# A change to a kernel

A Trainium2 kernel in Tile for eight cores. Each change is traced through the code before it is run; then its result is given, and at the end why.

## The reference

~~~python
import jax, jax.numpy as jnp
from jax import lax
import numpy as np
D_MODEL = 1024
BATCH = 1
SEQ = 512
DEPTH = 2
CHUNK = 64
N_MIXERS = 2
FOX_HEADS = 16
FOX_HEAD_DIM = D_MODEL // FOX_HEADS
FOX_Q_BLOCK = 128
FOX_IN = 3 * D_MODEL + FOX_HEADS
GLA_HEADS = 4
GLA_KEY_DIM = D_MODEL // 2
GLA_VAL_DIM = D_MODEL
GLA_DK = GLA_KEY_DIM // GLA_HEADS
GLA_DV = GLA_VAL_DIM // GLA_HEADS
GLA_GATE_RANK = 16
GLA_GATE_TAU = 16.0
GLA_IN = 2 * GLA_KEY_DIM + GLA_VAL_DIM + GLA_GATE_RANK + GLA_VAL_DIM
D_FF = 4 * D_MODEL
EPS = 1e-6
N_FOX_LAYERS = (DEPTH + 1) // 2
N_GLA_LAYERS = DEPTH // 2
kernel_name = 'fox_gla_hybrid_trunk'
def rms_norm(x, g):
    xf = x.astype(jnp.float32)
    y = xf * lax.rsqrt(jnp.mean(xf * xf, axis=-1, keepdims=True) + EPS)
    return (y * g.astype(jnp.float32)).astype(x.dtype)
def fox_mixer(h, w_in, b_f, w_out):
    B, S, _ = h.shape
    H, HD, QB = FOX_HEADS, FOX_HEAD_DIM, FOX_Q_BLOCK
    proj = h @ w_in
    q, k, v, f_logit = jnp.split(proj, [D_MODEL, 2 * D_MODEL, 3 * D_MODEL], axis=-1)
    q = q.reshape(B, S, H, HD)
    k = k.reshape(B, S, H, HD)
    v = v.reshape(B, S, H, HD)
    log_f = jax.nn.log_sigmoid((f_logit + b_f).astype(jnp.float32))
    c = jnp.cumsum(log_f, axis=1).transpose(0, 2, 1)
    nqb = S // QB
    q_blocks = q.reshape(B, nqb, QB, H, HD).transpose(1, 0, 3, 2, 4)
    cq_blocks = c.reshape(B, H, nqb, QB).transpose(2, 0, 1, 3)
    t_blocks = jnp.arange(S).reshape(nqb, QB)
    k_pos = jnp.arange(S)
    scale = HD ** -0.5
    def block(args):
        qb, cqb, tb = args
        logits = jnp.einsum('bhqd,bshd->bhqs', qb, k).astype(jnp.float32) * scale
        logits = logits + cqb[..., :, None] - c[:, :, None, :]
        mask = k_pos[None, :] <= tb[:, None]
        logits = jnp.where(mask, logits, -jnp.inf)
        p = jax.nn.softmax(logits, axis=-1)
        return jnp.einsum('bhqs,bshd->bqhd', p.astype(v.dtype), v)
    o = lax.map(block, (q_blocks, cq_blocks, t_blocks))
    o = o.transpose(1, 0, 2, 3, 4).reshape(B, S, D_MODEL)
    return o @ w_out
def gla_mixer(h, w_in, w_gate_up, b_gate, g_norm, w_out):
    B, S, _ = h.shape
    H, DK, DV, C = GLA_HEADS, GLA_DK, GLA_DV, CHUNK
    n = S // C
    proj = h @ w_in
    splits = [GLA_KEY_DIM, 2 * GLA_KEY_DIM, 2 * GLA_KEY_DIM + GLA_VAL_DIM,
              2 * GLA_KEY_DIM + GLA_VAL_DIM + GLA_GATE_RANK]
    q, k, v, z_lr, r = jnp.split(proj, splits, axis=-1)
    g = jax.nn.log_sigmoid((z_lr @ w_gate_up + b_gate).astype(jnp.float32)) / GLA_GATE_TAU
    def to_chunks(t, d):
        return t.astype(jnp.float32).reshape(B, n, C, H, d).transpose(1, 0, 3, 2, 4)
    qc = to_chunks(q, DK) * (DK ** -0.5)
    kc = to_chunks(k, DK)
    vc = to_chunks(v, DV)
    bc = jnp.cumsum(to_chunks(g, DK), axis=3)
    causal = jnp.tril(jnp.ones((C, C), dtype=bool))
    def step(state, inp):
        qj, kj, vj, bj = inp
        diff = bj[:, :, :, None, :] - bj[:, :, None, :, :]
        decay = jnp.exp(jnp.where(causal[:, :, None], diff, -jnp.inf))
        attn = jnp.einsum('bhtk,bhsk,bhtsk->bhts', qj, kj, decay)
        o = jnp.einsum('bhts,bhsv->bhtv', attn, vj) + \
            jnp.einsum('bhtk,bhkv->bhtv', qj * jnp.exp(bj), state)
        b_last = bj[:, :, -1, :]
        k_dec = kj * jnp.exp(b_last[:, :, None, :] - bj)
        state = state * jnp.exp(b_last)[..., None] + jnp.einsum('bhsk,bhsv->bhkv', k_dec, vj)
        return state, o
    state0 = jnp.zeros((B, H, DK, DV), jnp.float32)
    _, o = lax.scan(step, state0, (qc, kc, vc, bc))
    o = o.transpose(1, 0, 3, 2, 4).reshape(B, S, H, DV)
    o = o * lax.rsqrt(jnp.mean(o * o, axis=-1, keepdims=True) + EPS) * g_norm.astype(jnp.float32)
    o = o * jax.nn.silu(r.astype(jnp.float32)).reshape(B, S, H, DV)
    return o.reshape(B, S, D_MODEL).astype(h.dtype) @ w_out
def sqrelu_mlp(h, w_up, w_down):
    return jnp.square(jax.nn.relu(h @ w_up)) @ w_down
def setup_float32(seed: int = 0) -> dict:
    key = jax.random.key(0)
    ks = jax.random.split(key, 14)
    D = D_MODEL
    nrm = jax.random.normal
    x = nrm(ks[0], (BATCH, SEQ, D), jnp.float32)
    fox_w_in = nrm(ks[1], (N_FOX_LAYERS, D, FOX_IN), jnp.float32) * D ** -0.5
    fox_b_f = jax.random.uniform(ks[2], (N_FOX_LAYERS, FOX_HEADS), jnp.float32, 0.0, 3.0)
    fox_w_out = nrm(ks[3], (N_FOX_LAYERS, D, D), jnp.float32) * D ** -0.5
    gla_w_in = nrm(ks[4], (N_GLA_LAYERS, D, GLA_IN), jnp.float32) * D ** -0.5
    gla_w_gate_up = nrm(ks[5], (N_GLA_LAYERS, GLA_GATE_RANK, GLA_KEY_DIM), jnp.float32) * GLA_GATE_RANK ** -0.5
    gla_b_gate = 0.1 * nrm(ks[6], (N_GLA_LAYERS, GLA_KEY_DIM), jnp.float32)
    gla_norm_g = 1.0 + 0.05 * nrm(ks[7], (N_GLA_LAYERS, GLA_DV), jnp.float32)
    gla_w_out = nrm(ks[8], (N_GLA_LAYERS, GLA_VAL_DIM, D), jnp.float32) * GLA_VAL_DIM ** -0.5
    mlp_w_up = nrm(ks[9], (DEPTH, D, D_FF), jnp.float32) * D ** -0.5
    mlp_w_down = nrm(ks[10], (DEPTH, D_FF, D), jnp.float32) * D_FF ** -0.5
    norm_mix_g = 1.0 + 0.05 * nrm(ks[11], (DEPTH, D), jnp.float32)
    norm_mlp_g = 1.0 + 0.05 * nrm(ks[12], (DEPTH, D), jnp.float32)
    norm_final_g = 1.0 + 0.05 * nrm(ks[13], (D,), jnp.float32)
    return {'x': x, 'fox_w_in': fox_w_in, 'fox_b_f': fox_b_f, 'fox_w_out': fox_w_out,
            'gla_w_in': gla_w_in, 'gla_w_gate_up': gla_w_gate_up, 'gla_b_gate': gla_b_gate,
            'gla_norm_g': gla_norm_g, 'gla_w_out': gla_w_out,
            'mlp_w_up': mlp_w_up, 'mlp_w_down': mlp_w_down,
            'norm_mix_g': norm_mix_g, 'norm_mlp_g': norm_mlp_g, 'norm_final_g': norm_final_g}
def reference_float32(x, fox_w_in, fox_b_f, fox_w_out, gla_w_in, gla_w_gate_up, gla_b_gate,
              gla_norm_g, gla_w_out, mlp_w_up, mlp_w_down, norm_mix_g, norm_mlp_g,
              norm_final_g):
    h = x
    for i in range(DEPTH):
        j = i // N_MIXERS
        hn = rms_norm(h, norm_mix_g[i])
        if i % N_MIXERS == 0:
            h = h + fox_mixer(hn, fox_w_in[j], fox_b_f[j], fox_w_out[j])
        else:
            h = h + gla_mixer(hn, gla_w_in[j], gla_w_gate_up[j], gla_b_gate[j],
                              gla_norm_g[j], gla_w_out[j])
        h = h + sqrelu_mlp(rms_norm(h, norm_mlp_g[i]), mlp_w_up[i], mlp_w_down[i])
    return rms_norm(h, norm_final_g)
_drawn_inputs = setup_float32
def setup_float32(seed=0):
    import zlib
    import numpy as np
    out = dict(_drawn_inputs(seed))
    spreads = {}
    factors = {'gla_b_gate': 2.983, 'gla_norm_g': 3.142}
    for name, (base, spread) in spreads.items():
        noise = np.random.default_rng([zlib.crc32(name.encode()), seed]).standard_normal(out[name].shape)
        drawn = base * np.exp(spread * noise) if base else spread * noise
        out[name] = __import__('jax').numpy.asarray(drawn.astype(out[name].dtype))
    for name, factor in factors.items():
        out[name] = (out[name] * factor).astype(out[name].dtype)
    return out
def setup_inputs():
    return {k: jnp.asarray(v).astype(jnp.bfloat16) for k, v in setup_float32(0).items()}
def reference(**inputs):
    out = reference_float32(**{k: v.astype(jnp.float32) for k, v in inputs.items()})
    return jax.tree.map(lambda v: v.astype(jnp.bfloat16), out)
~~~

## The kernel

This version passes the check below. Parts that the changes do not touch are left out, as marked.

~~~python
import numpy as np
from concourse import mybir
import concourse.bass as bass
AF = mybir.ActivationFunctionType
OP = mybir.AluOpType
AX = mybir.AxisListType
BF = mybir.dt.bfloat16
F32 = mybir.dt.float32
U16 = mybir.dt.uint16
D = 1024
KT = 8
NCH = 4
T = 128
TC = 16
EPS = 1e-6
NEG = -1.0e30
ALL = ("core_a", "core_b", "hbm")
INF = 1e9
def input_shard_spec():
    return {
        "fox_b_f": (None, ALL),
        "fox_w_out": (None, ALL, None),
        "gla_w_gate_up": (None, None, ("core_a", "core_b")),
        "gla_b_gate": (None, ("core_a", "core_b")),
        "gla_norm_g": (None, "hbm"),
        "gla_w_out": (None, ALL, None),
# ... lines 27 to 29 left out
def _const_table():
    p = np.arange(128)[:, None]
    f = np.arange(128)[None, :]
    ident = (p == f).astype(np.float32)
    mqk = np.where(f <= p, 0.0, NEG).astype(np.float32)
    mkq = np.where(p <= f, 0.0, NEG).astype(np.float32)
    gmask = ((f >= p) & (f // 64 == p // 64)).astype(np.float32)
    pair = ((p % 16 == f % 16) & (p // 32 == f // 32)).astype(np.float32)
    stack = (p % 16 == np.arange(16)[None, :]).astype(np.float32)
# ... lines 39 to 43 left out
    tab = np.ascontiguousarray(np.concatenate([ident, stack, nm, mqk, mkq, pair, gmask], axis=1))
    return (tab.view(np.uint32) >> 16).astype(np.uint16)
class _Op:
    def __init__(self, alts, out, ins, after=None):
        self.alts, self.out, self.ins, self.after = alts, out, ins, after
# ... lines 49 to 53 left out
def _cost(eng, meth, out, ins):
    n = max([_n(out)] + ([_n(ins[0])] if meth == "tensor_reduce" else []))
# ... lines 56 to 62 left out
class _Eng:
    def __init__(self, name, eng):
        self.name, self.eng = name, eng
    def __getattr__(self, meth):
        def call(*a, **k):
            aps = [v for v in list(a) + list(k.values()) if hasattr(v, "tensor")]
            fn = getattr(self.eng, meth)
            out = aps[0]
            ins = aps[1:]
            return _Op([(self.name, lambda: fn(*a, **k), _cost(self.name, meth, out, ins))], out, ins)
# ... lines 73 to 76 left out
class _Wait:
    def __init__(self, flag):
        self.flag = flag
# ... lines 80 to 82 left out
class _Sched:
    def __init__(self, psum):
        self.clk = {e: 0.5 for e in ("pe", "act", "dve", "pool", "sp")}
        self.ready, self.used, self.owner = {}, {}, {}
        self.flags, self.live = set(), []
# ... lines 88 to 101 left out
    def est1(self, alt, op):
        eng = alt[0]
        t = self.clk[eng]
        for a in op.ins:
# ... lines 106 to 112 left out
    def est(self, item):
        if isinstance(item, _Wait):
            return -1.0 if item.flag in self.flags else INF
# ... lines 116 to 119 left out
            for a in item.need:
                t = max(t, self.dep("pe", a))
            return t
        if isinstance(item, list):
            return max(self.est1(o.alts[0], o) for o in item)
        return min(self.est1(a, item) for a in item.alts)
    def emit(self, op):
        alt = min(op.alts, key=lambda a: self.est1(a, op) + a[2])
        eng, fn, cost = alt
        if eng == "pe" and self.clk["pe"] < 6.0:
            cost *= 1.6
# ... lines 131 to 137 stand in the diff
        if op.after is not None:
            self.dma = max(self.dma, e + 0.25) + 0.73
            e = self.dma + op.after
            self.owner[k] = "dma"
        else:
            self.owner[k] = eng
        self.ready[k] = max(e, self.ready.get(k, 0.0))
    def free(self, *tiles):
        for t in tiles:
            k = t[:].tensor.name
            b = self.held.pop(k)
            self.banks[b] = max(self.used.get(k, {"x": 0.0}).values()) + 0.15
    def do(self, item):
        if isinstance(item, _Wait):
# ... lines 152 to 182 left out
def kernel(tc, ins, outs):
    nc = tc.nc
    ET = mybir.EngineType
    with tc.manual_schedule(engines={ET.PE, ET.Activation, ET.DVE, ET.Pool, ET.SP}):
        _body(tc, nc, ins, outs)
def _body(tc, nc, ins, outs):
    out = outs[0]
    x = ins["x"]
    pe, dve, act, sp, pool = nc.tensor, nc.vector, nc.scalar, nc.sync, nc.gpsimd
    P_, V_, A_, G_ = _Eng("pe", pe), _Eng("dve", dve), _Eng("act", act), _Eng("pool", pool)
    SYNC = mybir.DependencyInfo(mybir.DependencyClass.Sync, mybir.DependencyReason.DATA)
# ... lines 194 to 197 left out
    def mul(o, i, s):
        n = _n(o)
        more = [s] if hasattr(s, "tensor") else []
        return _Op([("act", lambda: act.mul(o, i, s), 0.075 + n * 0.00083),
                    ("dve", lambda: dve.tensor_scalar(o, i, s, None, OP.mult), 0.07 + n * 0.00104)], o, [i] + more)
# ... lines 203 to 209 left out
    E_ = _Either()
    tab = _const_table()
    NTAB = tab.shape[1]
    tab_d = nc.inline_tensor(tab, name="ctab")
    NA = 146
    sb = tc.sbuf_pool(name="sb", bufs=1)
    ps = tc.psum_pool(name="ps", bufs=1)
    with sb as sb, ps as ps:
        sd = _Sched(ps)
        def bank(shape, dt, name, *need):
            return _Bank(shape, dt, name, list(need))
        xs = sb.tile([T, D], BF, name="xs")
        sp.dma_start(out=xs[:], in_=x[0, 0:T, :])
        pid = sp.partition_id()
        act.preload_act_table_set("natural_log_exp_and_others")
        ctab = sb.tile([128, NTAB], U16, name="ctab_sb")
        act.dma_start(out=ctab[:, 0:NA], in_=tab_d[:, 0:NA])
        gl = sb.tile([16, 128], BF, name="gl")
        act.dma_start(out=gl[:], in_=ins["norm_mix_g"].rearrange("l (k p) -> (l k) p", p=128))
        wi = ins["fox_w_in"]
        wfq = [sb.tile([128, KT, 128], BF, name=f"wfq{j}") for j in range(3)]
        wfr = sb.tile([128, KT, 2], BF, name="wfr")
        xo = sb.tile([TC, NCH, D], BF, name="xo")
        def load_fox(j):
            sp.dma_start(out=wfq[j][:], in_=wi[0, :, bass.ds(pid * 128 + j * D, 128)].rearrange("(k p) c -> p k c", p=128))
        load_fox(2)
        sp.dma_start(out=xo[:], in_=x[0].rearrange("(c r t) d -> r t c d", c=NCH, t=TC)[bass.ds(pid, 1), :, :, :].squeeze(0))
        load_fox(0)
        load_fox(1)
        sp.dma_start(out=wfr[:], in_=wi[0, :, bass.ds(pid * 2 + 3 * D, 2)].rearrange("(k p) c -> p k c", p=128))
        bf2 = sb.tile([1, 2], BF, name="bf2")
        sp.dma_start(out=bf2[:], in_=ins["fox_b_f"][:, :])
        sp.dma_start(out=ctab[:, NA:], in_=tab_d[:, NA:])
        glb = sb.tile([25, 128], BF, name="glb")
        sp.dma_start(out=glb[0:16, :], in_=ins["norm_mlp_g"].rearrange("l (k p) -> (l k) p", p=128))
# ... lines 245 to 252 stand in the diff
                paced.append(d)
            if t:
                sd.ready[dst.tensor.name] = t
        wfo = sb.tile([128, D], BF, name="wfo")
        load(wfo[:], ins["fox_w_out"][0, :, :], 12.0)
# ... lines 258 to 270 stand in the diff
        wz = sb.tile([128, KT, 16], BF, name="wz")
# ... lines 272 to 288 stand in the diff
        mkq = cb16(NA + 128, 128)
        pairm = cb16(NA + 256, 128)
        gmask = sb.tile([128, 128], U16, name="gmask")
        rst = sb.tile([128, 128], F32, name="rst")
        onesb = sb.tile([128, 128], BF, name="onesb")
        onesf = sb.tile([128, 128], F32, name="onesf")
        epst = sb.tile([128, 1], F32, name="epst")
        wfp = sb.tile([128, KT, 128], BF, name="wfp")
        bfr = sb.tile([1, 128], BF, name="bfr")
        qa = [[sb.tile([128, T], BF, name=f"qa{h}{c}") for c in range(NCH)] for h in range(2)]
        ka = [[sb.tile([128, T], BF, name=f"ka{h}{c}") for c in range(NCH)] for h in range(2)]
        vx = [sb.tile([128, 3, 64], BF, name=f"vx{c}") for c in range(NCH)]
        mz = [sb.tile([128, 128], BF, name=f"mz{c}") for c in range(NCH)]
        at = [sb.tile([128, 128], BF, name=f"at{c}") for c in range(NCH)]
        kz = [sb.tile([128, 2, 128], BF, name=f"kz{c}") for c in range(NCH)]
        fc = [sb.tile([128, T], F32, name=f"fc{c}") for c in range(NCH)]
        gT = sb.tile([128, 16], F32, name="gT")
        gT2 = sb.tile([128, 25], F32, name="gT2")
        fb = sb.tile([128, 2], F32, name="fb")
        gb = sb.tile([128, 1], F32, name="gb")
        wc = sb.tile([128, KT, 128], BF, name="wc")
        wzT = sb.tile([16, KT, 128], BF, name="wzT")
        S = sb.tile([128, 128], F32, name="S")
# ... lines 312 to 318 stand in the diff
        hn0 = sb.tile([128, KT, T], BF, name="hn0")
        hres = [sb.tile([128, KT, TC], F32, name=f"h{c}") for c in range(NCH)]
        PW = 1026
        parts, recvs, mys, alls = {}, {}, {}, {}
        for b in range(4):
            for c in range(NCH):
                recvs[b, c] = recvs[0, c] if b == 3 else sb.tile([128, PW if b == 2 else D], BF, name=f"recv{b}{c}")
        for b in range(5):
            for c in range(0 if b else 1, NCH):
                mys[b, c] = sb.tile([128, KT, TC], BF, name=f"my{b}{c}")
                alls[b, c] = sb.tile([128, KT, 128] if b == 4 else [128, 8, KT, TC], BF, name=f"all{b}{c}")
        so = [t[:] for (b, c), t in recvs.items() if b < 3] + [t[:] for t in alls.values()]
        GCOL = {1: (gT2, 0), 2: (gT, 8), 3: (gT2, 8), 4: (gT2, 16)}
        for c in range(NCH):
            for h, (b, mb) in enumerate(((64, 96), (96, 64))):
# ... lines 334 to 338 left out
            pool.memset(F(mz[c][:]), 0.0)
# ... lines 340 to 346 left out
        with tc.collective(replica_groups=[list(range(8))], shared_outs=so, sems=36) as cc:
            sems = list(cc.sems)
            def xchg(dst, src, **kw):
                def fire():
                    s = sems.pop(0)
                    inc = cc.remote_dma_broadcast_einops(dst, src, remote_sem=s, **kw)
                    cc.wait_inc(s, inc, acquire=[dst])
                return _Op([("pool", fire, 0.1)], dst, [src], after=0.35)
            def setup():
                pw = yield bank([128, T], F32, "pw")
                while sd.clk["pe"] < 9.0:
                    yield P_.matmul(pw[:], onesb[:], onesb[:], start=True, stop=True)
                sd.free(pw)
            def gains():
                pgl = yield bank([128, 16], BF, "pgl", gl[:])
                yield P_.transpose(pgl[:], gl[:], ident[0:16, 0:16])
# ... lines 363 to 369 stand in the diff
                pbf = yield bank([128, 1], F32, "pbf", bfr[:])
                yield P_.matmul(pbf[:], bfr[:], onesb[0:1, 0:1], start=True, stop=True)
                yield V_.tensor_copy(fb[:, 0:1], pbf[:])
                yield V_.tensor_scalar(fb[:, 1:2], pbf[:], -1.0, None, OP.mult)
                sd.free(pbf)
                sd.flags.add("fconst")
            def gains2():
                pgl = yield bank([128, 25], BF, "pgl2", glb[:])
                yield P_.transpose(pgl[:], glb[:], ident[0:25, 0:25])
                yield V_.tensor_copy(gT2[:], pgl[:])
                sd.free(pgl)
                yield V_.tensor_copy(gmask[:], cb16(NA + 384, 128))
            def own():
                N = NCH * TC
                px = yield bank([128, KT, N], BF, "pown", xo[:])
                for k in range(KT):
                    yield [P_.transpose(px[:, k, c * TC:(c + 1) * TC], xo[:, c, k * 128:(k + 1) * 128],
                                        ident[0:TC, 0:TC]) for c in range(NCH)]
                sq0 = sb.tile([128, KT, N], BF, name="sq0")
                yield A_.activation(sq0[:], px[:], AF.Square)
                hg0 = sb.tile([128, KT, N], F32, name="hg0")
                yield V_.tensor_tensor(hg0[:], px[:], gT[:, 0:8].unsqueeze(2).to_broadcast([128, KT, N]), OP.mult)
                ps0 = yield bank([128, N], F32, "ps0", sq0[:])
                yield [P_.matmul(ps0[:], onesb[:], sq0[:, k, :], start=(k == 0), stop=(k == KT - 1)) for k in range(KT)]
                rs0 = sb.tile([128, N], F32, name="rs0")
                yield A_.activation(rs0[:], ps0[:], AF.Ln, bias=epst[:], scale=1.0 / D)
                sd.free(ps0)
# ... lines 397 to 413 stand in the diff
                    pw = yield bank([128, 4, 128], F32, "pwc", wzT[:])
                    yield [P_.matmul(pw[:, k, :], wzT[:, q * 4 + k, :], gu[:], start=True, stop=True) for k in range(4)]
                    yield copy(wc[:, q * 4:(q + 1) * 4, :], pw[:])
                    sd.free(pw)
                pb = yield bank([128, 1], F32, "pgb", gub[:])
                yield P_.matmul(pb[:], gub[:], onesb[0:1, 0:1], start=True, stop=True)
                yield V_.tensor_copy(gb[:], pb[:])
                sd.free(pb)
                sd.flags.add("gconst")
            def pre():
                a = sb.tile([128, 1], F32, name="ssa")
                b = sb.tile([128, 1], F32, name="ssb")
                sq = tmp(0, "sqa", [128, 512], BF, "ls")
                sv = tmp(0, "sqb", [128, 512], BF, "gmn")
                yield A_.activation(sq[:], xs[:, 0:512], AF.Square, accum_out=a[:])
                yield V_.scalar_tensor_tensor(sv[:], xs[:, 512:1024], 1.0, xs[:, 512:1024], OP.mult, OP.mult, accum_out=b[:])
                yield V_.tensor_tensor(a[:], a[:], b[:], OP.add)
                yield A_.activation(a[:], a[:], AF.Ln, bias=epst[:], scale=1.0 / D)
                yield A_.activation(a[:], a[:], AF.Exp, scale=-0.5)
                px = yield bank([128, KT, T], BF, "px", a[:])
# ... lines 434 to 440 stand in the diff
                                       gT[:, 4:8].unsqueeze(2).to_broadcast([128, 4, T]), OP.mult)
                sd.free(px)
                sd.flags.add(("hn", 0))
            def boundary(b, c, stage):
                p0 = sd.cur.prio
                sd.cur.prio = (-1, c)
# ... lines 447 to 453 stand in the diff
                    l1 = tmp(c, "l1", [128, 1], F32)
                    yield A_.activation(l1[:], pq[:], AF.Ln, bias=epst[:], scale=1.0 / 256)
# ... lines 456 to 462 stand in the diff
                pr = yield bank([128, KT, TC], F32, f"pr{b}{c}", rv[:], sk)
                yield [P_.matmul(pr[:, k, :], rv[:, k * 128:(k + 1) * 128], sk, start=True, stop=True) for k in range(KT)]
                h = hres[c]
                yield V_.tensor_tensor(h[:], pr[:], h[:], OP.add)
                sd.free(pr)
                gt, g0 = GCOL[b + 1]
                gain = gt[:, g0:g0 + 8].unsqueeze(2).to_broadcast([128, KT, TC])
                my = mys[b + 1, c]
                if b in (0, 2):
                    yield V_.tensor_tensor(my[:], h[:], gain, OP.mult)
                    sd.spawn(rownorm(c), (stage, c))
                else:
                    sq = tmp(c, "sq", [128, KT, TC], BF)
                    yield V_.tensor_tensor(sq[:], h[:], h[:], OP.mult)
                    hg = tmp(c, "hg", [128, KT, TC], F32)
                    yield E_.tensor_tensor(hg[:], h[:], gain, OP.mult)
                    pss = yield bank([128, TC], F32, f"pss{b}{c}", sq[:])
                    yield [P_.matmul(pss[:], onesb[:], sq[:, k, :], start=(k == 0), stop=(k == KT - 1)) for k in range(KT)]
                    rs = tmp(c, "rs", [128, TC], F32)
                    yield A_.activation(rs[:], pss[:], AF.Ln, bias=epst[:], scale=1.0 / D)
                    sd.free(pss)
                    yield A_.activation(rs[:], rs[:], AF.Exp, scale=-0.5)
# ... lines 485 to 491 stand in the diff
                    yield xchg(alls[4, c][:], ft[:].rearrange_multi_partition("(k t) d -> k t d", k=8), repeat="R k t d -> S (R t) k d")
                else:
                    yield xchg(alls[b + 1, c][:], my[:], repeat="R p k t -> S p R k t")
                sd.cur.prio = (stage, c)
            def rownorm(c):
                sq = tmp(c, "sq", [128, KT, TC], BF)
                yield E_.tensor_tensor(sq[:], hres[c][:], hres[c][:], OP.mult)
                pss = yield bank([128, TC], F32, f"prn{c}", sq[:])
                yield [P_.matmul(pss[:], onesb[:], sq[:, k, :], start=(k == 0), stop=(k == KT - 1)) for k in range(KT)]
                rs = tmp(c, "rs", [128, TC], F32)
# ... lines 502 to 508 stand in the diff
                return parts[b, c]
            def out_proj(b, c, lhs, w):
                pt = new_part(b, c)
                n = len(lhs)
                for hf in range(2):
                    po = yield bank([128, 512], F32, f"po{b}{c}{hf}", lhs[-1])
                    for f in range(n):
                        yield P_.matmul(po[:], lhs[f], w(f, hf), start=(f == 0), stop=(f == n - 1))
                    sd.spawn(evac(b, c, hf, po), sd.cur.prio)
                yield _Wait(("ev", b, c, 0))
                yield _Wait(("ev", b, c, 1))
            def evac(b, c, hf, po):
                yield copy(parts[b, c][:, hf * 512:(hf + 1) * 512], po[:])
                sd.free(po)
                sd.flags.add(("ev", b, c, hf))
            R = slice(64, 99)
            def fchain(c, pf):
                a = tmp(c, "fa", [128, T], F32, "rr")
                mn = tmp(c, "fmn", [128, T], F32, "bb")
                yield A_.activation(a[R, :], pf[R, :], AF.Abs, bias=fb[R, 0:1])
                yield A_.activation(mn[R, :], pf[R, :], AF.Relu, bias=fb[R, 1:2], scale=-1.0)
                sd.free(pf)
                yield A_.activation(a[R, :], a[R, :], AF.Exp, scale=-1.0)
                yield A_.activation(a[R, :], a[R, :], AF.Ln, bias=1.0)
                yield E_.tensor_tensor(a[R, :], a[R, :], mn[R, :], OP.add)
                if c:
                    yield _Wait(("c", c - 1))
                cn = fc[c]
                yield V_.tensor_tensor_scan(cn[R, :], onesf[R, :], a[R, :],
                                            0.0 if c == 0 else fc[c - 1][R, T - 1:T], OP.mult, OP.add)
                sd.flags.add(("c", c))
                hi = tmp(c, "fhi", [128, T], BF, "km")
                yield E_.tensor_copy(hi[R, :], cn[R, :])
                t1 = tmp(c, "ft1", [128, T], F32, "bc")
                yield V_.scalar_tensor_tensor(t1[R, :], hi[R, :], nm1[R, :], cn[R, :], OP.mult, OP.add)
                mid = tmp(c, "fmid", [128, T], BF, "qm")
                yield E_.tensor_copy(mid[R, :], t1[R, :])
                for h, b in ((0, 64), (1, 96)):
                    r = slice(b, b + 3)
                    yield V_.scalar_tensor_tensor(ka[h][c][r, :], mid[r, :], nm2[r, :], t1[r, :], OP.mult, OP.add)
                sd.flags.add(("f", c))
            def pass1(c, h, mb):
                s1 = yield bank([128, 4, T], F32, f"s1{c}{h}", qa[h][c][:], ka[h][c][:])
# ... lines 552 to 558 stand in the diff
            def pass2(c, h, pT):
                s2 = yield bank([128, 4, T], F32, f"s2{c}{h}", qa[h][c][:])
# ... lines 561 to 567 stand in the diff
            def fox(c):
                hn = alls[0, c] if c else hn0
                rhs = (lambda k: hn[:, :, k, :]) if c else (lambda k: hn[:, k, :])
                pr = sd.cur.prio
                yield _Wait(("hn", c))
                for j in (2, 0, 1):
                    pj = yield bank([128, T], F32, f"pj{c}{j}", hn[:], wfq[j][:])
                    yield [P_.matmul(pj[:], wfq[j][:, k, :], rhs(k), start=(k == 0), stop=(k == KT - 1))
                           for k in range(KT)]
                    sd.spawn(qkv(c, j, pj), pr)
                    if j == 2:
                        yield _Wait("fconst")
                        pf = yield bank([128, T], F32, f"pff{c}", hn[:], wfp[:])
                        yield [P_.matmul(pf[:], wfp[:, k, :], rhs(k), start=(k == 0), stop=(k == KT - 1))
                               for k in range(KT)]
                        sd.spawn(fchain(c, pf), (-1, c))
                for j in range(3):
                    yield _Wait(("qkv", c, j))
                yield _Wait(("f", c))
                if c:
                    yield _Wait(("kv", c - 1))
                sd.flags.add(("kv", c))
                for h, mb in ((0, 96), (1, 64)):
                    sd.spawn(pass1(c, h, mb), pr)
# ... lines 592 to 598 stand in the diff
                pts = [tmp(c, f"pT{h}", [128, 4, T], BF, "ls" if h == 0 else "gmn") for h in range(2)]
                for h in range(2):
                    sd.spawn(pass2(c, h, pts[h]), pr)
                yield _Wait(("p2", c, 0))
                yield _Wait(("p2", c, 1))
                po = yield bank([128, 2, T], F32, f"pav{c}", pts[0][:], pts[1][:])
                yield [P_.matmul(po[:, h, :], vx[kt][:, h:h + 2, :], pts[h][:, kt, :], start=(kt == 0), stop=(kt == c))
                       for h in range(2) for kt in range(c + 1)]
                den = tmp(c, "den", [128, T], F32, "eq")
                yield A_.activation(den[0:64, :], po[64:128, 0, :], AF.Ln)
                yield A_.activation(den[64:128, :], po[0:64, 1, :], AF.Ln)
                yield A_.activation(den[:], den[:], AF.Exp, scale=-1.0)
                oT = tmp(c, "oT", [128, T], BF, "y")
                yield V_.tensor_tensor(oT[0:64, :], po[0:64, 0, :], den[0:64, :], OP.mult)
                yield V_.tensor_tensor(oT[64:128, :], po[64:128, 1, :], den[64:128, :], OP.mult)
                sd.free(po)
                yield from out_proj(0, c, [oT[:]], lambda f, hf: wfo[:, hf * 512:(hf + 1) * 512])
            def qkv(c, j, pj):
                if j == 2:
                    vT = tmp(c, "vT", [128, T], BF)
# ... lines 619 to 625 stand in the diff
                    for h in range(2):
                        src = pj[h * 64:(h + 1) * 64, :]
                        yield (mul(qa[h][c][0:64, :], src, 0.125) if j == 0 else copy(ka[h][c][0:64, :], src))
                    sd.free(pj)
                sd.flags.add(("qkv", c, j))
            def relu2(c, q, pu, u2):
                r = tmp(c, f"relu{q}", [128, 2, T], BF, ("rr", "bb")[q])
                yield A_.activation(r[:], pu[:], AF.Relu)
                sd.free(pu)
                yield V_.tensor_tensor(u2[:], r[:], r[:], OP.mult)
                sd.flags.add(("u", sd.cur.tag))
            def mlp(l, c):
                hn = alls[1 + 2 * l, c]
                us, ws = [], []
                for q in range(2):
                    pu = yield bank([128, 2, T], F32, f"pu{l}{c}{q}", hn[:], wup[l][1][:])
                    for f in range(2):
                        ff = 2 * q + f
                        yield [P_.matmul(pu[:, f, :], wup[l][k // 4][:, k % 4, ff * 128:(ff + 1) * 128], hn[:, :, k, :],
                                         start=(k == 0), stop=(k == KT - 1)) for k in range(KT)]
# ... lines 646 to 648 left out
                for q in range(2):
                    yield _Wait(("u", l, c, q))
                yield from out_proj(1 + 2 * l, c, us, lambda f, hf: wdn[l][f // 2][:, f % 2, hf * 512:(hf + 1) * 512])
            def relu2(l, c, q, pu, u2):
# ... lines 653 to 655 left out
                yield V_.tensor_tensor(u2[:], r[:], r[:], OP.mult)
                sd.flags.add(("u", l, c, q))
            GT = {}
            def gate(c, pg):
# ... lines 660 to 662 left out
                yield V_.tensor_scalar(mn[:, 0, :], pg[:, 0, :], gb[:], 0.0, OP.add, OP.min)
                yield A_.activation(ls[:, 0, :], ls[:, 0, :], AF.Exp, scale=-1.0)
                yield A_.activation(ls[:, 0, :], ls[:, 0, :], AF.Ln, bias=1.0)
                yield E_.tensor_tensor(ls[:, 0, :], mn[:, 0, :], ls[:, 0, :], OP.subtract)
                bb = tmp(c, "bb", [128, 2, 64], F32)
                yield V_.tensor_tensor_scan(bb[:].rearrange("p a b -> p (a b)"), rst[:], ls[:, 0, :], 0.0, OP.mult, OP.add)
                bc = tmp(c, "bc", [128, 2, 64], F32)
                yield E_.tensor_tensor(bc[:], bb[:], bb[:, :, 31:32].to_broadcast([128, 2, 64]), OP.subtract)
                yield E_.tensor_scalar(bc[:], bc[:], 1280.0, -1280.0, OP.min, OP.max)
# ... lines 672 to 680 left out
                sd.flags.add(("gate", c))
            def silu(c, pg):
# ... lines 683 to 686 left out
                yield V_.tensor_scalar(mn[:], pg[:], 0.0, None, OP.min)
                yield V_.tensor_copy(rr[:], pg[:])
                sd.free(pg)
                yield A_.activation(ls[:], ls[:], AF.Exp, scale=-1.0)
                yield A_.activation(ls[:], ls[:], AF.Ln, bias=1.0)
                yield E_.tensor_tensor(ls[:], mn[:], ls[:], OP.subtract)
                sr = tmp(c, "mr2", [128, T], F32, "sr")
                yield A_.activation(sr[:], ls[:], AF.Exp)
                yield E_.tensor_tensor(sr[:], rr[:], sr[:], OP.mult)
                GT["sr", c] = sr
                sd.flags.add(("silu", c))
            def gv(c, pv0):
                vT = tmp(c, "vT", [128, T], BF)
# ... lines 700 to 706 stand in the diff
                GT["v", c] = v
                sd.flags.add(("gv", c))
            def gla(c):
                hn = alls[2, c]
                pr = sd.cur.prio
                def proj(name, w, bt=None):
                    pj = yield bank([128, 2, T] if bt else [128, T], F32, f"{name}{c}", hn[:], w[:])
                    yield [P_.matmul(pj[:, 0, :] if bt else pj[:], w[:, k, :], hn[:, :, k, :],
                                     start=(k == 0), stop=(k == KT - 1)) for k in range(KT)]
                    return pj
                yield _Wait("gconst")
                pg = yield from proj("pgg", wc, True)
                sd.spawn(gate_free(c, pg), (-1, c))
                pk0 = yield from proj("pgk", wg[1])
                pq0 = yield from proj("pgq", wg[0])
                pv0 = yield from proj("pgv0", wg[3])
                sd.spawn(gv(c, pv0), pr)
                prr = yield from proj("pgr", wg[2])
                sd.spawn(silu(c, prr), pr)
                yield _Wait(("gate", c))
                eq, ek, ee = GT[c]
                km = tmp(c, "km", [128, T], BF)
                yield V_.tensor_tensor(km[:], pk0[:], ek[:], OP.mult)
                sd.free(pk0)
                qm = tmp(c, "qm", [128, T], BF)
                yield V_.scalar_tensor_tensor(qm[:], pq0[:], float(128 ** -0.5), eq[:], OP.mult, OP.mult)
                sd.free(pq0)
# ... lines 734 to 740 stand in the diff
                kv = yield bank([128, 2, 128], F32, f"kv{c}", kz[c][:])
                for j in range(2):
                    yield P_.matmul(kv[:, j, :], kz[c][:, j, :], v[:], start=True, stop=True)
                sd.spawn(intra(c, km, qm), pr)
                if c:
                    yield _Wait(("S", c - 1))
                sms = []
                for j in range(2):
                    if c == 0 and j == 0:
                        yield A_.mul(S[:], kv[:, j, :], ee[:, 2, j:j + 1])
                        continue
                    sm = tmp(c, f"sm{j}", [128, 128], BF)
                    yield E_.tensor_scalar(sm[:], S[:], ee[:, 0, j:j + 1], None, OP.mult)
# ... lines 754 to 758 left out
                    yield V_.scalar_tensor_tensor(S[:], S[:], ee[:, 1, j:j + 1], kvs[:], OP.mult, OP.add)
                sd.free(kv)
                sd.flags.add(("S", c))
                yield _Wait(("intra", c))
                yield _Wait(("silu", c))
                sr = GT["sr", c]
                po = yield bank([128, T], F32, f"pgo{c}", at[c][:], sms[-1][1][:])
                yield P_.matmul(po[:], v[:], at[c][:], start=True, stop=False, skip_group_check=True)
                for j, sm in sms:
                    yield P_.matmul(po[:, j * 64:(j + 1) * 64], sm[:], qm[:, j * 64:(j + 1) * 64], start=False,
                                    stop=(j == 1), skip_group_check=True)
                y = tmp(c, "y", [128, T], BF)
                yield V_.scalar_tensor_tensor(y[:], po[:], gT2[:, 24:25], sr[:], OP.mult, OP.mult)
                sd.spawn(sumsq(c, po), (-1, c))
                yield from out_proj(2, c, [y[:]], lambda f, hf: wgo[:, hf * 512:(hf + 1) * 512])
                yield _Wait(("ss", c))
# ... lines 775 to 782 left out
            def intra(c, km, qm):
                pa = yield bank([128, 128], F32, f"pa{c}", km[:], qm[:])
                yield P_.matmul(pa[:], km[:], qm[:], start=True, stop=True)
                yield V_.copy_predicated(at[c][:], gmask[:], pa[:])
                sd.free(pa)
                sd.flags.add(("intra", c))
            def sumsq(c, po):
                o2 = tmp(c, "o2", [128, T], BF)
                yield A_.activation(o2[:], po[:], AF.Square)
                sd.free(po)
                pt = new_part(2, c)
                pss = yield bank([128, 1], F32, f"pgss{c}", o2[:])
                yield P_.matmul(pss[:], o2[:], onesb[:, 0:1], start=True, stop=True)
                yield V_.tensor_copy(pt[:, D:D + 1], pss[:])
                yield V_.scalar_tensor_tensor(pt[:, D + 1:D + 2], pss[:], 1.0, pt[:, D:D + 1], OP.mult, OP.subtract)
                sd.free(pss)
                sd.flags.add(("ss", c))
            def chunk(c):
                yield from fox(c)
                yield from boundary(0, c, 1)
                yield from mlp(0, c)
                yield from boundary(1, c, 2)
                yield from gla(c)
                yield from boundary(2, c, 3)
                yield from mlp(1, c)
                yield from boundary(3, c, 4)
                a = alls[4, c]
# ... lines 810 to 817 stand in the diff
            sd.spawn(pre(), (-3, 1))
            sd.spawn(own(), (-2, 0))
            for c in range(NCH):
                sd.spawn(chunk(c), (0, c))
            sd.spawn(gains2(), (6, 0))
            sd.spawn(gateconst(), (6, 1))
            sd.spawn(setup(), (9, 0))
            sd.run()
~~~

## The check

Each version is built for the chip and then run in the instruction-level simulator with its race detector on. The run must end, and the outputs must be finite and agree with the reference within bounds. A version can fail by a data race, a semaphore race, a deadlock, NaN or inf, wrong values, a read of memory that it has not written, or a refusal by the build. The simulator fills memory that was never written with NaN and refuses most reads of bytes that still belong to an earlier tile. Tile gives a tile its slot at its first write; tiles of one tag take their slots in the order in which the code first writes them, while other ready work may be reordered; a deadlock over slots is found when the kernel is built. The race detector takes semaphore waits and drains, with what follows from them, as order. Queue order serves between TensorE's matmuls and transposes, except in the row-tile case below; on another engine it does not order a compute instruction's write after an earlier compute instruction's read, whatever the distance. It also counts as data races, when nothing orders them, two engines on one PSUM bank and 32-partition quadrant, reads included; two matmuls from different row tiles of one tiling mode into one bank and quadrant; and two Pool instructions in which different Q7 cores both read or both write the same 16 partitions, the cores being counted from each operand's start partition. A wait on an engine's compute instruction covers its earlier compute instructions. Most reads of SBUF or PSUM bytes last written under another tensor's name are refused, padding included.

## Change 1, to the kernel above

~~~diff
--- before.py
+++ after.py
@@ -131,7 +131,7 @@
         s = self.est1(alt, op)
         e = s + cost
         self.clk[eng] = e
-        fn()
+        op.res = fn()
         for a in op.ins + [op.out]:
             self.used.setdefault(self.key(a), {})[eng] = e
         k = self.key(op.out)
@@ -245,8 +245,10 @@
         sp.dma_start(out=glb[16:24, :], in_=ins["norm_final_g"].rearrange("(k p) -> k p", p=128))
         sp.dma_start(out=glb[24:25, :], in_=ins["gla_norm_g"][:, :])
         paced = []
-        def load(dst, src, t=None, big=True):
+        def load(dst, src, t=None, big=True, hold=None):
             d = sp.dma_start(out=dst, in_=src)
+            if hold is not None:
+                tc.add_manual_dep(d.ins, hold.ins.name, SYNC, reason="first exchanges go ahead of the weights")
             if big:
                 if len(paced) >= 2:
                     tc.add_manual_dep(d.ins, paced[-2].ins.name, SYNC, reason="pace the weight loads")
@@ -258,13 +260,13 @@
         wup = [[sb.tile([128, 4, 512], BF, name=f"wup{l}{q}") for q in range(2)] for l in range(2)]
         wdn = [[sb.tile([128, 2, D], BF, name=f"wdn{l}{q}") for q in range(2)] for l in range(2)]
         def load_mlp(l, t):
+            hold, t = (t, 13.0) if l == 0 else (None, t)
             u = ins["mlp_w_up"][l, :, :].rearrange("(k p) c -> p k c", p=128)
             d = ins["mlp_w_down"][l, :, :].rearrange("(k p) c -> p k c", p=128)
             for q in range(2):
-                load(wup[l][q][:], u[:, q * 4:(q + 1) * 4, :], t + 1.6 * q)
+                load(wup[l][q][:], u[:, q * 4:(q + 1) * 4, :], t + 1.6 * q, hold=hold)
             for q in range(2):
                 load(wdn[l][q][:], d[:, q * 2:(q + 1) * 2, :], t + 3.2 + 1.6 * q)
-        load_mlp(0, 17.0)
         gi = ins["gla_w_in"]
         headi = pid // 2
         wg = [sb.tile([128, KT, 128], BF, name=f"wg{j}") for j in range(4)]
@@ -272,17 +274,19 @@
         gu = sb.tile([16, 128], BF, name="gu")
         gub = sb.tile([1, 128], BF, name="gub")
         wgo = sb.tile([128, D], BF, name="wgo")
-        load(wz[:], gi[0, :, 2048:2064].rearrange("(k p) c -> p k c", p=128), 24.0, False)
-        load(gu[:], ins["gla_w_gate_up"][0, :, :], 24.5, False)
-        load(gub[:], ins["gla_b_gate"][:, :], 25.0, False)
-        for i, (j, off) in enumerate([(2, pid * 128 + 2064), (3, pid * 128 + 1024), (0, headi * 128), (1, headi * 128 + 512)]):
-            load(wg[j][:], gi[0, :, bass.ds(off, 128)].rearrange("(k p) c -> p k c", p=128), 27.0 + 1.5 * i)
-        load(wgo[:], ins["gla_w_out"][0, :, :], 33.0)
-        load_mlp(1, 35.0)
+        def loads(hold):
+            load_mlp(0, hold)
+            load(wz[:], gi[0, :, 2048:2064].rearrange("(k p) c -> p k c", p=128), 20.0, False)
+            load(gu[:], ins["gla_w_gate_up"][0, :, :], 20.0, False)
+            load(gub[:], ins["gla_b_gate"][:, :], 20.5, False)
+            for i, (j, off) in enumerate([(1, headi * 128 + 512), (0, headi * 128), (3, pid * 128 + 1024), (2, pid * 128 + 2064)]):
+                load(wg[j][:], gi[0, :, bass.ds(off, 128)].rearrange("(k p) c -> p k c", p=128), 22.0 + 1.6 * i)
+            load(wgo[:], ins["gla_w_out"][0, :, :], 28.0)
+            load_mlp(1, 30.0)
         F = lambda a: a.bitcast(F32)
         cb16 = lambda o, n: ctab[:, o:o + n].bitcast(BF)
-        ident = sb.tile([128, 128], BF, name="ident")
-        stack = sb.tile([128, 16], BF, name="stack")
+        ident = cb16(0, 128)
+        stack = cb16(128, 16)
         nm = sb.tile([128, 2], F32, name="nm")
         nm1, nm2 = nm[:, 0:1], nm[:, 1:2]
         mqk = cb16(NA, 128)
@@ -312,7 +316,6 @@
         sk2 = [sb.tile([128, TC], BF, name=f"sk2{c}") for c in range(NCH)]
         pool.memset(onesb[:], 1.0)
         pool.memset(epst[:], EPS)
-        dve.tensor_copy(ident[:], cb16(0, 128))
         pool.memset(bfr[:], 0.0)
         pool.memset(F(wfp[:]), 0.0)
         pool.memset(onesf[:], 1.0)
@@ -363,7 +366,6 @@
                 yield V_.tensor_copy(gT[:, 0:16], pgl[:])
                 sd.free(pgl)
                 yield V_.tensor_copy(nm[:], cb16(144, 2))
-                yield V_.tensor_copy(stack[:], cb16(128, 16))
                 for h, b in ((0, 64), (1, 96)):
                     yield V_.tensor_copy(wfp[:, :, b:b + 3], wfr[:, :, h:h + 1].to_broadcast([128, KT, 3]))
                     yield V_.tensor_copy(bfr[:, b:b + 3], bf2[:, h:h + 1].to_broadcast([1, 3]))
@@ -397,17 +399,19 @@
                 yield A_.activation(rs0[:], rs0[:], AF.Exp, scale=-0.5)
                 for c in range(1, NCH):
                     cs = slice(c * TC, (c + 1) * TC)
-                    yield V_.tensor_tensor(mys[0, c][:], hg0[:, :, cs], rs0[:, cs].unsqueeze(1).to_broadcast([128, KT, TC]),
-                                           OP.mult)
+                    op = V_.tensor_tensor(mys[0, c][:], hg0[:, :, cs], rs0[:, cs].unsqueeze(1).to_broadcast([128, KT, TC]),
+                                          OP.mult)
+                    yield op
                     yield xchg(alls[0, c][:], mys[0, c][:], repeat="R p k t -> S p R k t")
                     sd.flags.add(("hn", c))
+                loads(op.res)
                 sd.cur.prio = (6, 0)
                 for c in range(NCH):
                     yield copy(hres[c][:], px[:, :, c * TC:(c + 1) * TC])
                 sd.free(px)
             def gateconst():
                 pt = yield bank([16, KT, 128], BF, "pwz", wz[:])
-                yield [P_.transpose(pt[:, k, :], wz[:, k, :], ident[:]) for k in range(KT)]
+                yield [P_.transpose(pt[:, k, :], wz[:, k, :], ident) for k in range(KT)]
                 yield copy(wzT[:], pt[:])
                 sd.free(pt)
                 for q in range(2):
@@ -434,7 +438,7 @@
                 for q in range(2):
                     qs = slice(q * 512, (q + 1) * 512)
                     yield V_.tensor_scalar(xs[:, qs], xs[:, qs], a[:], None, OP.mult)
-                    yield [P_.transpose(px[:, k, :], xs[:, k * 128:(k + 1) * 128], ident[:]) for k in range(q * 4, q * 4 + 4)]
+                    yield [P_.transpose(px[:, k, :], xs[:, k * 128:(k + 1) * 128], ident) for k in range(q * 4, q * 4 + 4)]
                 for k in range(4):
                     yield A_.mul(hn0[:, k, :], px[:, k, :], gT[:, k:k + 1])
                 yield V_.tensor_tensor(hn0[:, 4:8, :], px[:, 4:8, :],
@@ -447,7 +451,7 @@
                 w = PW if b == 2 else D
                 rv = recvs[b, c]
                 yield xchg(rv[:], parts[b, c][:, 0:w], rearrange="R (S t) e -> S (R t) e")
-                sk = stack[:]
+                sk = stack
                 if b == 2:
                     pq = yield bank([128, 1], F32, f"pq{c}", rv[:])
                     yield [P_.matmul(pq[:], pairm, rv[:, D + j:D + j + 1], start=(j == 0), stop=(j == 1)) for j in range(2)]
@@ -456,7 +460,7 @@
                     sd.free(pq)
                     yield A_.activation(l1[:], l1[:], AF.Exp, scale=-0.5)
                     sk = tmp(c, "sk", [128, TC], BF)
-                    yield V_.tensor_scalar(sk[:], stack[:], l1[:], None, OP.mult)
+                    yield V_.tensor_scalar(sk[:], stack, l1[:], None, OP.mult)
                     sk = sk[:]
                 elif b != 0:
                     sk = sk2[c][:]
@@ -485,7 +489,7 @@
                     yield V_.tensor_tensor(my[:], hg[:], rs[:].unsqueeze(1).to_broadcast([128, KT, TC]), OP.mult)
                 if b == 3:
                     pf = yield bank([128, 128], BF, f"pf{c}", my[:])
-                    yield P_.transpose(pf[:], my[:].rearrange("p k t -> p (k t)"), ident[:])
+                    yield P_.transpose(pf[:], my[:].rearrange("p k t -> p (k t)"), ident)
                     ft = tmp(c, "ft", [128, 128], BF)
                     yield copy(ft[:], pf[:])
                     sd.free(pf)
@@ -502,7 +506,7 @@
                 yield A_.activation(rs[:], pss[:], AF.Ln, bias=epst[:], scale=1.0 / D)
                 sd.free(pss)
                 yield A_.activation(rs[:], rs[:], AF.Exp, scale=-1.0)
-                yield E_.tensor_tensor(sk2[c][:], rs[:], stack[:], OP.mult)
+                yield E_.tensor_tensor(sk2[c][:], rs[:], stack, OP.mult)
             def new_part(b, c):
                 if (b, c) not in parts:
                     parts[b, c] = sb.tile([128, PW], BF, name=f"part{b}{c}", tag=f"part{c}")
@@ -552,7 +556,7 @@
                 for kt in range(c):
                     yield P_.matmul(s1[:, kt, :], qa[h][c][:], ka[h][kt][:], start=True, stop=True, skip_group_check=True)
                 yield [P_.matmul(s1[:, c, :], qa[h][c][:], ka[h][c][:], start=True, stop=False, skip_group_check=True),
-                       P_.matmul(s1[:, c, :], ident[:], mqk, start=False, stop=True, skip_group_check=True)]
+                       P_.matmul(s1[:, c, :], ident, mqk, start=False, stop=True, skip_group_check=True)]
                 yield V_.tensor_reduce(mz[c][:, mb:mb + 1], s1[:, 0:c + 1, :], AX.XY, OP.max, negate=True)
                 sd.free(s1)
                 sd.flags.add(("p1", c, h))
@@ -561,7 +565,7 @@
                 for kt in range(c):
                     yield P_.matmul(s2[:, kt, :], ka[h][kt][:], qa[h][c][:], start=True, stop=True, skip_group_check=True)
                 yield [P_.matmul(s2[:, c, :], ka[h][c][:], qa[h][c][:], start=True, stop=False, skip_group_check=True),
-                       P_.matmul(s2[:, c, :], ident[:], mkq, start=False, stop=True, skip_group_check=True)]
+                       P_.matmul(s2[:, c, :], ident, mkq, start=False, stop=True, skip_group_check=True)]
                 yield A_.activation(pT[:, 0:c + 1, :], s2[:, 0:c + 1, :], AF.Exp)
                 sd.free(s2)
                 sd.flags.add(("p2", c, h))
@@ -592,7 +596,7 @@
                 yield _Wait(("p1", c, 0))
                 yield _Wait(("p1", c, 1))
                 pm = yield bank([128, T], F32, f"pm{c}", mz[c][:])
-                yield P_.matmul(pm[:], mz[c][:], ident[:], start=True, stop=True)
+                yield P_.matmul(pm[:], mz[c][:], ident, start=True, stop=True)
                 yield copy(qa[0][c][96:97, :], pm[96:97, :])
                 yield copy(qa[1][c][64:65, :], pm[64:65, :])
                 sd.free(pm)
@@ -619,7 +623,7 @@
                     yield copy(vT[:], pj[:])
                     sd.free(pj)
                     pv = yield bank([128, T], BF, f"pv{c}", vT[:])
-                    yield P_.transpose(pv[:], vT[:], ident[:])
+                    yield P_.transpose(pv[:], vT[:], ident)
                     yield copy(vx[c][:, 0:3:2, :], pv[:].rearrange("p (h d) -> p h d", h=2))
                     sd.free(pv)
                 else:
@@ -700,7 +704,7 @@
                 yield copy(vT[:], pv0[:])
                 sd.free(pv0)
                 pv = yield bank([128, T], BF, f"pgv{c}", vT[:])
-                yield P_.transpose(pv[:], vT[:], ident[:])
+                yield P_.transpose(pv[:], vT[:], ident)
                 v = tmp(c, "gv", [128, 128], BF)
                 yield copy(v[:], pv[:])
                 sd.free(pv)
@@ -734,7 +738,7 @@
                 yield _Wait(("gv", c))
                 v = GT["v", c]
                 pk = yield bank([128, 128], BF, f"pk{c}", km[:])
-                yield P_.transpose(pk[:], km[:], ident[:])
+                yield P_.transpose(pk[:], km[:], ident)
                 yield A_.copy(kz[c][0:64, 0, :], pk[0:64, :])
                 yield V_.tensor_copy(kz[c][64:128, 1, :], pk[64:128, :])
                 sd.free(pk)
@@ -810,8 +814,8 @@
                 o = out[0, c * T:(c + 1) * T, :]
                 yield _Op([("sp", lambda: sp.dma_start(out=o, in_=a[:].rearrange("p k d -> p (k d)")), 0.4)],
                           o, [a[:]])
-            for t, v in ((xs, 2.6), (wfq[2], 4.8), (xo, 5.1), (wfq[0], 6.3), (wfq[1], 7.8), (wfr, 8.5), (gl, 3.5),
-                         (ident, 2.2), (bf2, 8.0), (onesb, 0.3), (glb, 10.0), (mys[1, 0], 0.0)):
+            for t, v in ((xs, 2.6), (wfq[2], 5.2), (xo, 5.6), (wfq[0], 7.0), (wfq[1], 8.4), (wfr, 8.9), (gl, 3.5),
+                         (ctab, 2.9), (bf2, 9.0), (onesb, 0.3), (glb, 10.0), (mys[1, 0], 0.0)):
                 sd.ready[t[:].tensor.name] = v
             sd.clk["pool"] = 3.0
             sd.spawn(gains(), (-3, 0))
~~~

### Trace

1. Hunks in order.
 - `emit`: `op.res = fn()` keeps the instruction handle.
 - `load`: new `hold`, a manual SYNC dependency.
 - `load_mlp`: layer 0 takes the handle as `t` and uses 13.0; its early call is gone.
 - `loads(hold)`: now holds the loads of `wup`/`wdn` for both layers, `wz`, `gu`, `gub`, `wg` and `wgo`, with new times and `wg` order.
 - `ident` and `stack`: now views of `ctab` columns 0:128 and 128:144; their tiles and copies are removed.
 - `own`: keeps `op` and calls `loads(op.res)` after its three exchanges.
 - The remaining hunks turn `ident[:]`/`stack[:]` into `ident`/`stack`.
 - Ready table: new times, `ctab` replaces `ident`.

2. `op.res`. `_Op.__init__` assigns plain attributes and no `__slots__` is printed. In `own` each trip does `yield op`, then yields the `xchg`, so by `loads(op.res)` the c=3 op has been emitted. For `V_`, `fn` is `lambda: fn(*a, **k)`, which returns the engine call's result; `hold.ins.name` then matches the use of `d.ins` on a DMA. `fire` returns None, which nobody reads.

3. `load_mlp(0, hold)`: `hold, t = (t, 13.0) if l == 0 else (None, t)` gives hold=instruction, t=13.0. Loads go to 13.0, 14.6, 16.2 and 17.8. For l=1, t=30.0 and hold is None. `paced` holds the `wfo` load first, so wup0's first load has no pacing edge (len 1), the second is paced on `wfo`, and so on backward. Can the hold form a cycle? It points at a vector multiply emitted earlier, whose inputs are `hg0` and `rs0`; those need `xo`, `gT` and `onesb`, whose DMAs precede on the SP queue. No cycle through the held loads.

4. `ident` view. `cb16` returns `ctab[:, o:o+n].bitcast(BF)`, an access pattern; `ident[0:16, 0:16]` slices it further. `mqk = cb16(NA, 128)` was already such a view and a matmul operand. Columns 0:128 start at byte 0, columns 128:144 at byte 256, both aligned to bf16. The writer is `act.dma_start(out=ctab[:, 0:NA], ...)` with NA=146, under the same tensor name, before any generator runs. The later SP DMA writes columns 146 on, disjoint. `stack` feeds a matmul, a VectorE scale and an `E_` product, all SBUF reads, none in PSUM. These operands are legal.

5. Now the moved loads. They were issued before `sd.run()`; they are now issued only when `own` reaches the end of its exchange loop. Which readers of the moved tiles lie outside a chain behind `own`?
 - `wup[0]`, `wdn[0]`: `mlp(0, c)` follows `fox(c)` and `boundary(0, c, 1)`. For c=0 `fox` needs `wfq[1]`, ready 8.4, while `own` starts at 5.6 with priority (-2, 0). The estimate places the load first.
 - `wg`, `wgo`, `wup[1]`, `wdn[1]`: later still; `gla` also waits for `"gconst"`.
 - `wz`, `gu`, `gub`: read by `gateconst`, a separate generator spawned at (6, 1).

6. `gateconst` from its top: `pt = yield bank([16, KT, 128], BF, "pwz", wz[:])`, then transposes of `wz[:, k, :]` for k=0..7. There is no `_Wait` before them. What held them back before was the table: `load(wz[:], ..., 24.0, False)` set `sd.ready["wz"]` to 24.0 before the run. Now that assignment happens inside `loads`. The printed ready table lists xs, wfq, xo, wfr, gl, ctab, bf2, onesb, glb and mys[1, 0]; not wz, gu or gub.

7. What does the scheduler take for a name with no entry? The body of `dep` is left out. Could a missing entry mean "not ready"? The printed passing code speaks against that. Its table had no `ctab`, yet `V_.tensor_copy(nm[:], cb16(144, 2))` and the `mqk` matmuls read it. `epst`, filled by a raw `pool.memset`, is the bias of many activations and has no printed entry. In `pre`, `accum_out=a[:]` becomes an element of `ins` and `ssa` has never been written. A missing entry as INF would stall all of them, so it acts as a small finite time; `emit` itself uses `self.ready.get(k, 0.0)`.

8. Could priority keep `gateconst` behind `own` anyway? The selection code is left out too. `setup`, at the lower priority (9, 0), emits matmuls `while sd.clk["pe"] < 9.0`; it is useful only if items are picked by estimated start, with priority secondary. Under such a pick, `gateconst`'s bank item is available from about 0.5, and its list of transposes at max(wz: about 0, ident through `ctab`: 2.9) = 2.9. `own` cannot start its transposes before `xo` at 5.6, then needs Square, the reduction, Ln, Exp and three multiplies before `loads` runs. So the transposes are traced first.

9. Consequence: the eight transposes read `wz` before any instruction writing it exists. Dependencies follow traced accesses, so no read-after-write edge to the later DMA can form; the later DMA is ordered only as a write after that read. The bytes of `wz` were never written. The same path then reads `gu` in the `pwc` matmuls and `gub` in `pgb`; `wc`, `gb` would be built from garbage. The first event is the read in the transposes, before any output NaN.

10. Remaining places. `loads` issues its DMAs on the SP queue after the early loads; `out` stores go out much later. Removing `ident`'s copy takes away a vector write which PE waited for; PE now waits for the ACT-issued DMA of `ctab` directly. Space shrinks by two small tiles. The later `wg` order (1, 0, 3, 2) loads the same offsets per j: 2 with 2064, 3 with 1024, 0 with headi*128, 1 with +512. All match.

11. Weighing. The views and the hold close. The moved loads leave `gateconst` with neither a flag nor a ready time for `wz`. The forecast is a read of never-written `wz` by the transposes, met before NaN could reach a result; the residual doubt lies in the left-out `dep` and selection lines, and in whether the builder itself refuses the unwritten tile.

Verdict before the run: it reads memory that it has not written, or goes out of bounds (chance of passing: 13 in 100).

### Result

The version produced NaN or inf.

~~~text
concourse.bass_interp.WorkerFailure: Worker process crashed during simulation: 1 (exit code 1), 2 (exit code 1), 3 (exit code 1), 4 (exit code 1), 5 (exit code 1), 6 (exit code 1), 7 (exit code 1), 8 (exit code 1)
Worker 1 raised bass_rust.NonfiniteError: pwz_318 has 16384 nan elements, 100%
(The other workers' errors are in this exception's `raised`, and on stderr.)
~~~

## Trying a fix

Step 9 of the trace names this fault: `gateconst` transposes `wz` before `loads` writes it. The message's 16384 NaN elements, 100%, are all of `pwz`, 16 × 8 × 128. A flag set after `loads(op.res)` must hold `gateconst`; this also covers `gu` and `gub`.

~~~diff
--- before.py
+++ after.py
@@ -406,4 +406,5 @@
                     sd.flags.add(("hn", c))
                 loads(op.res)
+                sd.flags.add("wloads")
                 sd.cur.prio = (6, 0)
                 for c in range(NCH):
@@ -411,4 +412,5 @@
                 sd.free(px)
             def gateconst():
+                yield _Wait("wloads")
                 pt = yield bank([16, KT, 128], BF, "pwz", wz[:])
                 yield [P_.transpose(pt[:, k, :], wz[:, k, :], ident) for k in range(KT)]
~~~

The flag exists only once all moved loads are traced, so the reads of `wz`, `gu` and `gub` get their edges and ready times. `own` never waits on `gateconst`, so no cycle forms. The other moved tiles are reached only after chunk 0's attention and exchange, estimated well past the end of `own`. The doubt is a second fault in the `ctab` views or the late loads, hidden until now because every worker stopped at `pwz`. Chance of passing: 87 in 100.

The patched version passed the check.

The pass bears out the cause and cures the fault: `gateconst` is held until the moved loads are traced, and the change is kept whole; the patched version was not run on a chip. "every worker stopped at `pwz`" goes beyond the message, which names `pwz` for Worker 1 only. "estimated well past the end of `own`" rests on left-out selection lines. A wait in `chunk` before `mlp` would secure `wup` and `wdn`.

## Why change 1 failed

Tile takes dependencies from the accesses traced so far, so a read traced ahead of its write gets no wait for it. This rests on the code and on how Tile tracks accesses. In the kernel before the change, the loads of `wz`, `gu` and `gub` were traced before `sd.run()`, so no generator could come ahead of them.

On a chip (not run) the harm remains: the transposes take whatever SBUF holds, and nothing rebuilds `wzT` and `wc` afterwards.

The trace in hindsight. The forecast of a failure and its mechanism were right, but the verdict named the wrong kind: the run ended in NaN, not in a refused read. Steps 6 to 9 decided it. Step 11 is false where it says that the read is "met before NaN could reach a result": the read was not refused, and the NaN was reported in the bank that the transposes write. Step 3 is false where it says that the DMAs of `xo`, `gT` and `onesb` precede on the SP queue: only that of `xo` does, while `gT` comes from `gl`, loaded by `act.dma_start`, and `onesb` is filled by `pool.memset`; its conclusion that no cycle forms does not depend on this. Step 5 leaves the reads in `mlp` to an estimate; the patched version adds no wait there and passed, so the estimate held in this schedule, though no flag enforces it. Step 8's order rested on selection lines left out and on a guess from `setup`; the failing run bears out that the transposes came before the load. It also settles step 7's doubt, since a missing ready entry did not hold `wz` back, and step 11's, since the build accepted the tile.

To carry over. When a load moves from before a hand-written scheduler's run into one of its generators, list every generator that reads the loaded tile and check that each read is traced after the load, by a flag set once the load is issued or by a chain of waits that leads back to it. An estimated start time can give the right order in one schedule, but it does not enforce it.
